# A change to a kernel

A Trainium2 kernel in raw Bass. Each change is traced through the code before it is run; then its result is given, and at the end why.

## The inputs

From the reference program:

~~~python
D_MODEL = 1024
BATCH = 1
SEQ = 1024
DEPTH = 1
DEC_BATCH = 8
DEC_SEQ = 4
PAST_LEN = 4096
PAGE_SIZE = 128
N_HEADS = 8
HEAD_DIM = 64
D_ATTN = N_HEADS * HEAD_DIM
Q_BLOCK = 128
FORGET_BIAS_MIN = 2.0
FORGET_BIAS_MAX = 12.0
D_GMLP = D_MODEL // 2
GMLP_GROUPS = 4
GMLP_GROUP_DIM = D_GMLP // GMLP_GROUPS
CHUNK = 128
N_GROUPS = 4
EXPERTS_PER_GROUP = 4
N_EXPERTS = N_GROUPS * EXPERTS_PER_GROUP
TOP_K = 2
D_EXPERT = D_MODEL // 4
ALPHA = (2.0 * DEPTH) ** 0.25
BETA = (8.0 * DEPTH) ** -0.25
LN_EPS = 1e-5
ADA_SCALE = 0.2
SPLIT_SIZES = (D_ATTN, D_ATTN, D_ATTN, N_HEADS, D_GMLP, D_GMLP, D_MODEL, D_MODEL)
SPLIT_POINTS = tuple(int(s) for s in np.cumsum(SPLIT_SIZES)[:-1])
D_IN = int(sum(SPLIT_SIZES))
kernel_name = 'fox_gmlp_hmoe_deepnorm_adaln_step'
~~~

The reference program's inputs, by name, type and shape:

~~~text
x_prompt: float32 [1, 1024, 1024]
x_sample: float32 [8, 4, 1024]
c_prompt: float32 [1, 1024]
c_sample: float32 [8, 1024]
cache_k: float32 [1, 320, 128, 8, 64]
cache_v: float32 [1, 320, 128, 8, 64]
cache_logf: float32 [1, 320, 128, 8]
page_table: int32 [8, 32]
w_ada: float32 [1, 1024, 6144]
b_ada: float32 [1, 6144]
w_in: float32 [1, 1024, 4616]
b_f: float32 [1, 8]
gmlp_ln_g: float32 [1, 512]
gmlp_ln_b: float32 [1, 512]
w_s: float32 [1, 4, 128, 128]
b_s: float32 [1, 4, 128]
w_attn_out: float32 [1, 512, 1024]
w_gmlp_out: float32 [1, 512, 1024]
w_o: float32 [1, 1024, 1024]
ln1_g: float32 [1, 1024]
ln1_b: float32 [1, 1024]
w_group_router: float32 [1, 1024, 4]
b_group_router: float32 [1, 4]
w_expert_router: float32 [1, 1024, 16]
b_expert_router: float32 [1, 16]
w_exp_gate: float32 [1, 16, 1024, 256]
w_exp_up: float32 [1, 16, 1024, 256]
w_exp_down: float32 [1, 16, 256, 1024]
ln2_g: float32 [1, 1024]
ln2_b: float32 [1, 1024]
~~~

## The kernel

This version passes the check below. Parts that the changes do not touch are left out, as marked.

~~~python
from contextlib import ExitStack
import numpy as np
import concourse.bass as bass
from concourse import mybir
F32 = mybir.dt.float32
I32 = mybir.dt.int32
ALU = mybir.AluOpType
ACT = mybir.ActivationFunctionType
AX = mybir.AxisListType
P = 128
D = 1024
KD = D // P
SEQ = 1024
DEC_B, DEC_S = 8, 4
NS = DEC_B * DEC_S
T = SEQ + NS
PT = SEQ // P
NT = PT + 1
BLK = T // 3
H, HD = 8, 64
DA = H * HD
DG = 512
NGRP = DG // P
PAGES = 32
# ... lines 25 to 27 left out
COL_U = COL_F + H
# ... lines 29 to 36 left out
TILE_ROWS = [P] * PT + [NS]
START = 1
class Chain:
    def __init__(self, eng, sem):
        self.eng, self.sem, self.base, self.n = eng, sem, 0, 0
# ... lines 42 to 46 left out
        self.before, self.per = self.base + self.n, per
# ... lines 48 to 51 left out
class Mem:
# ... lines 53 to 57 left out
    def sem(self, name):
        self.taken.append(self.nc.alloc_semaphore(f"{self.tag}_{name}"))
        return self.taken[-1]
    def sems(self, name, n):
        return [self.sem(f"{name}{i}") for i in range(n)]
    def start(self, sems):
        for sem in sems:
            self.nc.gpsimd.sem_inc(sem, START)
# ... lines 66 to 70 left out
def modulate(nc, io, g, ps):
    with ExitStack() as ctx:
# ... lines 73 to 95 left out
        with nc.Block() as block:
            @block.sync
            def _(sp):
# ... lines 99 to 101 left out
                with sp.Fori(0, 3) as it:
# ... lines 103 to 138 left out
            def _(pe):
# ... lines 140 to 145 left out
                with pe.Fori(0, 3) as it:
# ... lines 147 to 181 left out
            def _(dve):
# ... lines 183 to 187 left out
                with dve.Fori(0, 3) as it:
# ... lines 189 to 197 left out
                mT = ps[:, 3, 0:32 * KD].rearrange("p (r k n) -> p r k n", r=2, n=16)
                nc.vector.tensor_copy(modT[:, 0], mT[:, 0, :, 0:NB]).then_inc(modT_copied, 1)
                nc.vector.tensor_scalar(modT[:, 1], mT[:, 1, :, 0:NB], 1.0, None, ALU.add).then_inc(modT_copied, 1)
# ... lines 201 to 216 left out
def project_in(nc, io, g, ps):
    with ExitStack() as ctx:
        m = Mem(nc, ctx, "pin")
        w = [m.sb(f"w{i}", [P, KD, 512]) for i in range(2)]
        w_f = m.sb("w_f", [P, KD, H])
        bf = m.sb("bf", [H, 1])
        f_x, f_e, f_u, f_l = (m.sb(n, [H, T]) for n in ("f_x", "f_e", "f_u", "f_l"))
        f_one = m.sb("f_one", [H, SEQ])
        logfT, ncumT, logf = m.sb("logfT", [H, T]), m.sb("ncumT", [H, T]), m.sb("logf", [P, NT, H])
# ... lines 226 to 234 left out
        GROUPS = 2 * NT
        USES = GROUPS // 6
        m.start(w_used + free)
        with nc.Block() as block:
            @block.sync
            def _(sp):
                with nc.allow_non_contiguous_dma(reason="eight columns"):
                    sp.dma_start(w_f[:], w_v[:, :, COL_F:COL_F + H]).then_inc(f_in, 16)
                    sp.dma_start(bf[:], io["b_f"].rearrange("a h -> h a")).then_inc(f_in, 16)
                with sp.Fori(0, 2) as it:
# ... lines 245 to 250 left out
            def _(pe):
                pe.wait_ge(f_in, 32)
                for k in range(KD):
                    for j in range(3):
                        last = nc.tensor.matmul(ps[32 * j:32 * j + H, 6, 0:BLK], w_f[:, k, :],
                                                g.hT[:, k, j * BLK:(j + 1) * BLK], start=(k == 0), stop=(k == KD - 1))
                last.then_inc(f_full, 1)
                with pe.Fori(0, 2) as it:
                    for s in range(2):
                        pe.wait_ge(w_in[s], 16 * it + 16)
                        for t in range(NT):
                            n = s * NT + t
                            b, use, rows = n % 6, n // 6, TILE_ROWS[t]
                            pe.wait_ge(free[b], START + it * USES + use)
# ... lines 265 to 269 left out
                for i in range(NGRP):
                    for j in range(3):
                        n = 3 * i + j
                        b = n % 6
                        pe.wait_ge(free[b], START + 2 * USES)
# ... lines 275 to 280 left out
                for r, src in enumerate((logfT, ncumT)):
                    for t in range(NT):
                        rows = TILE_ROWS[t]
                        last = nc.tensor.transpose(ps[0:rows, 7, (r * NT + t) * H:(r * NT + t + 1) * H],
                                                   src[:, t * P:t * P + rows], g.ident[0:H, 0:H])
                last.then_inc(fT_done, 1)
            def evacuate(eng, copy, parity):
                with eng.Fori(0, 2) as it:
                    for n in range(GROUPS):
                        b, use, s, t = n % 6, n // 6, n // NT, n % NT
                        if b % 2 == parity:
                            eng.wait_ge(full[b], it * USES + use + 1)
                            if t == NT - 1:
                                eng.sem_inc(w_used[s], 1)
                            copy(g.z[0:TILE_ROWS[t], bass.ds(it, 1), s, t, :].rearrange("p a n -> p (a n)"),
                                 ps[0:TILE_ROWS[t], b, :]).then_inc(free[b], 1)
            @block.vector
            def _(dve):
# ... lines 299 to 301 left out
                for j in range(3):
                    last = nc.vector.tensor_scalar(f_x[:, j * BLK:(j + 1) * BLK], ps[32 * j:32 * j + H, 6, 0:BLK],
# ... lines 304 to 332 left out
                for r, dst in enumerate((logf, g.ncum)):
                    nc.vector.tensor_copy(dst[:, 0:PT, :], ps[:, 7, r * NT * H:(r * NT + PT) * H]
                                          .rearrange("p (t h) -> p t h", h=H)).then_inc(f_abs, 1)
                    nc.vector.tensor_copy(dst[0:NS, PT, :], ps[0:NS, 7, (r * NT + PT) * H:(r + 1) * NT * H])\
# ... lines 337 to 350 left out
            def _(pool):
                for b in range(6):
                    pool.wait_ge(free[b], START + 2 * USES)
# ... lines 354 to 365 left out
def gmlp(nc, io, g, ps):
    with ExitStack() as ctx:
# ... lines 368 to 382 left out
        with nc.Block() as block:
            @block.sync
            def _(sp):
# ... lines 386 to 392 left out
                with nc.allow_non_contiguous_dma(reason="4x4 corners of w_s, transposed"):
# ... lines 394 to 414 left out
            def _(act):
                for t in range(NT):
                    at = gv[0:TILE_ROWS[t], t, :]
# ... lines 418 to 421 left out
            def _(pe):
# ... lines 423 to 427 left out
                for t in range(NT):
                    rows, b = TILE_ROWS[t], t % 2
# ... lines 430 to 436 left out
            def _(dve):
# ... lines 438 to 445 left out
                for t in range(NT):
                    rows = TILE_ROWS[t]
# ... lines 448 to 450 left out
                for t in range(NT):
                    rows = TILE_ROWS[t]
# ... lines 453 to 459 left out
                def norm(t):
                    rows = TILE_ROWS[t]
# ... lines 462 to 470 left out
                        u = g.uT[:, :, t * P:(t + 1) * P]
                        spt = sp_b[b][:]
                        nc.vector.tensor_tensor(spt, ps[:, 1 + b, :].rearrange("p (g t) -> p g t", g=NGRP), bs[:],
                                                ALU.add).then_inc(sp_free[b], 1)
                    else:
                        u = g.uT[:, :, SEQ:T]
                        spt = sp_b[b][:, :, 0:NS]
                        split = "p g (b s) -> p g b s"
                        nc.vector.tensor_tensor(spt.rearrange(split, s=DEC_S),
                                                ps[:, 1 + b, 0:NGRP * NS].rearrange("p (g b s) -> p g b s", g=NGRP, s=DEC_S),
                                                bs[:, :, 0:DEC_S].unsqueeze(2).to_broadcast([P, NGRP, DEC_B, DEC_S]),
                                                ALU.add).then_inc(sp_free[b], 1)
                    dve.wait_ge(sp_free[b], t // 2 + 1)
                    link(nc.vector.tensor_tensor(u, spt, u, ALU.mult))
                for t in range(NT + 1):
                    if t < NT:
                        norm(t)
                    if t:
                        gate(t - 1)
def attend_prompt(nc, io, g, ps):
    HA = HD + 2
    LAG, NPB = 3, 4
    UNITS = 2 * PT
    QB = 4
    groups, upto = [], {}
    for hh in range(2):
        for which in range(2):
            for half in range(2):
                groups.append(("qk", hh, which, half))
    for u in range(UNITS):
        i = u // 2
        for kb in range(0, i + 1, 4):
            groups.append(("p", u, kb, min(4, i + 1 - kb)))
        upto[u] = len(groups)
    USES = len(groups) // 2
    assert len(groups) % 2 == 0
    with ExitStack() as ctx:
        m = Mem(nc, ctx, "pat")
        qa, ka = m.sb("qa", [P, PT, 2, HA]), m.sb("ka", [P, PT, 2, HA])
        va = m.sb("va", [P, PT, 2 * HD])
        qkT = m.sb("qkT", [HA, 2, 2, SEQ])
        pr = [m.sb(f"pr{i}", [P, SEQ]) for i in range(NPB)]
        prT = [m.sb("prT", [P, PT, QB * P]), g.z[:, 1, 1, 0:PT, :]]
        nmax, rsum = m.sb("nmax", [P, NPB]), m.sb("rsum", [P, NPB])
        cum = m.sb("cum", [P, PT, H])
        one_set, cum_set = m.sem("one_set"), m.sem("cum_set")
        qk_staged, v_staged = m.sem("qk_staged"), m.sem("v_staged")
        t_full, t_free = m.sems("t_full", 2), m.sems("t_free", 2)
        s_full, masked, have_max = m.sems("s_full", 2), m.sem("masked"), m.sem("have_max")
# ... lines 520 to 525 stand in the diff
        m.start(t_full + pv_done + t_free + exped + pv_free)
        with nc.Block() as block:
            @block.gpsimd
            def _(pool):
                nc.gpsimd.memset(qa[:, :, :, HD:HD + 1], 1.0).then_inc(one_set, 1)
# ... lines 531 to 547 stand in the diff
                with pe.Fori(0, H // 2) as it:
                    def group(n):
                        b, use = n % 2, n // 2
                        pe.wait_ge(t_free[b], START + it * USES + use)
                        what, *at = groups[n]
                        if what == "qk":
                            hh, which, half = at
                            for i in range(4):
                                last = nc.tensor.transpose(ps[0:HA, 4 + b, i * P:(i + 1) * P],
                                                           (qa, ka)[which][:, 4 * half + i, hh, :], g.ident[:])
                        else:
                            u, kb, n_kb = at
                            for i in range(n_kb):
                                last = nc.tensor.transpose(ps[:, 4 + b, i * P:(i + 1) * P],
                                                           pr[u % NPB][:, (kb + i) * P:(kb + i + 1) * P], g.ident[:])
                        last.then_inc(t_full[b], 1)
                    def scores(u):
                        i, hh = u // 2, u % 2
                        if u >= 2:
                            pe.wait_ge(exped[(u - 2) % NPB], START + it * PER_BUF + (u - 2) // NPB + 1)
                        else:
                            pe.wait_ge(exped[(u - 2) % NPB], START + it * PER_BUF)
                        for at in range(0, (i + 1) * P, 512):
                            n = min(512, (i + 1) * P - at)
                            last = nc.tensor.matmul(ps[:, 2 * (u % 2) + at // 512, 0:n], qkT[:, hh, 0, i * P:(i + 1) * P],
                                                    qkT[:, hh, 1, at:at + n], start=True, stop=True)
                        last.then_inc(s_full[u % 2], 1)
                    def values(qb):
                        for b, count in enumerate(t_count(it, upto[2 * QB * (qb + 1) - 1])):
                            pe.wait_ge(t_free[b], START + count)
                        pe.wait_ge(v_staged, it + 1)
                        pe.wait_ge(pv_free[qb], START + it)
                        for kb in range(QB * (qb + 1)):
                            q0 = max(0, kb - QB * qb) * P
                            for hh in range(2):
                                last = nc.tensor.matmul(ps[hh * HD:(hh + 1) * HD, 6 + qb, q0:QB * P],
                                                        va[:, kb, hh * HD:(hh + 1) * HD], prT[hh][:, kb, q0:QB * P],
                                                        start=(kb == 0), stop=(kb == QB * (qb + 1) - 1))
                        last.then_inc(pv_done[qb], 1)
                    pe.wait_ge(qk_staged, 4 * it + 4)
                    for n in range(8):
                        group(n)
                    for b, count in enumerate(t_count(it, 8)):
                        pe.wait_ge(t_free[b], START + count)
                    for n in range(UNITS + LAG):
                        if n < UNITS:
                            scores(n)
                        u = n - LAG
                        if u >= 0:
# ... lines 597 to 601 left out
            def copy_group(eng, copy, it, n):
                b, use = n % 2, n // 2
                eng.wait_ge(t_full[b], START + it * USES + use + 1)
# ... lines 605 to 608 left out
                else:
                    u, kb, n_kb = at
                    i, hh = u // 2, u % 2
                    if i < QB:
                        eng.wait_ge(pv_done[1], START + it)
                    else:
                        eng.wait_ge(pv_done[0], START + it + 1)
# ... lines 616 to 618 left out
            def copy_values(eng, copy, it, qb):
                eng.wait_ge(pv_done[qb], START + it + 1)
# ... lines 621 to 623 left out
            def _(dve):
                with dve.Fori(0, H // 2) as it:
# ... lines 626 to 657 left out
            def _(act):
                nc.scalar.preload_act_table(ACT.Exp)
                with act.Fori(0, H // 2) as it:
                    def exps(u):
                        k, keys = u % NPB, (u // 2 + 1) * P
                        act.wait_ge(have_max, it * UNITS + u + 1)
                        if u >= NPB:
                            for b, count in enumerate(t_count(it, upto[u - NPB])):
                                act.wait_ge(t_full[b], START + count)
                        else:
                            for b, count in enumerate(t_count(it, 0)):
                                act.wait_ge(t_full[b], START + count)
# ... lines 670 to 684 left out
def attend_sample(nc, io, g, ps):
    UP, QUADS = 16, 4
    R = H * DEC_S
# ... lines 688 to 690 left out
    with ExitStack() as ctx:
        m = Mem(nc, ctx, "sat")
        table_in_order, table = (m.sb(n, [1, DEC_B * PAGES], I32) for n in ("table_in_order", "table"))
        page_rows = m.sb("page_rows", [P, 2], I32)
        lfT = m.sb("lfT", [P, H, DEC_B * PAGES])
        quad_sum, later = m.sb("quad_sum", [P, H, 2 * UNITS * 2]), m.sb("later", [P, H, 2 * UNITS * 2])
# ... lines 697 to 706 left out
        own_head = m.sb("own_head", [P, H, HD])
# ... lines 708 to 710 left out
        own_seq = m.sb("own_seq", [R, DEC_B, NS])
        row_h = m.sb("row_h", [P, 1])
        row_q, key_q = m.sb("row_q", [R, 1]), m.sb("key_q", [R, DEC_B, NS])
        head_row = m.sb("head_row", [H, R])
        fold = m.sb("fold", [P, R])
        s_new, rsum_new, nmax_new = m.sb("s_new", [R, DEC_B, NS]), m.sb("rsum_new", [R, DEC_B]), m.sb("nmax_new", [R, DEC_B])
        p_newT = m.sb("p_newT", [NS, DEC_B * R])
        q_new, k_new, v_new = (m.sb(n, [NS, DA]) for n in ("q_new", "k_new", "v_new"))
        new_in = m.sem("new_in")
        parts_m, parts_l = m.sb("parts_m", [DEC_B, 9, R]), m.sb("parts_l", [DEC_B, 9, R])
        parts_w = m.sb("parts_w", [DEC_B, 9, R])
        top, total = m.sb("top", [DEC_B, R]), m.sb("total", [DEC_B, R])
        share, share_new = m.sb("share", [P, DEC_B, 2]), m.sb("share_new", [R, DEC_B])
        o_new = m.sb("o_new", [P, 2, HD])
        table_ready = m.sem("table_ready")
        table_in, rows_in, lf_in = m.sem("table_in"), m.sem("rows_in"), m.sems("lf_in", 2)
        pool_own, own = m.sem("pool_own"), m.sem("own")
        lfT_done, lfT_copied = m.sems("lfT_done", 4), m.sem("lfT_copied")
        qk_done, qk_copied, diag_ready = m.sem("qk_done"), m.sem("qk_copied"), m.sem("diag_ready")
        later_ready, consts = m.sem("later_ready"), m.sem("consts")
        staged = m.sems("staged", 2)
        k_in, v_in = m.sems("k_in", 4), m.sems("v_in", 4)
        t_full = [m.sems(f"t_full{e}", 4) for e in range(2)]
        t_copied, kT_used = m.sems("t_copied", 4), m.sems("kT_used", 2)
        s_done, have_max, exped = m.sems("s_done", 2), m.sems("have_max", 2), m.sems("exped", 2)
        prT_done, prT_copied = m.sems("prT_done", 2), m.sems("prT_copied", 2)
        pv_done, o_read, o_masked = m.sems("pv_done", 4), m.sems("o_read", 2), m.sems("o_masked", 2)
        kept, seen = m.sems("kept", 2), m.sem("seen")
        c_pe, c_dve, c_act, shifted = m.sem("c_pe"), m.sem("c_dve"), m.sem("c_act"), m.sem("shifted")
        k_pool = io["cache_k"][0].rearrange("n p h d -> n p (h d)")
        v_pool = io["cache_v"][0].rearrange("n p h d -> n p (h d)")
        n_pool = io["cache_k"].shape[1]
        m.start(t_full[0] + t_full[1] + t_copied + kT_used + s_done + exped + prT_done + pv_done + o_read + kept)
        def pipeline(eng, unit):
            unit(0, 0, None)
            with eng.Fori(0, DEC_B - 1) as b:
                unit(b, 1, (b, 0))
                unit(b + 1, 0, (b, 1))
            unit(DEC_B - 1, 1, (DEC_B - 1, 0))
        with nc.Block() as block:
            @block.sync
            def _(sp):
                sp.dma_start(table_in_order[:], io["page_table"].rearrange("b n -> (b n)").rearrange("(a n) -> a n", a=1))\
                    .then_inc(table_in, 16)
                sp.dma_start(q_new[:], g.q_rows).then_inc(new_in, 16)
                for dst, src in ((k_new, io["new_k_sample"]), (v_new, io["new_v_sample"])):
                    sp.dma_start(dst[:], src[0].rearrange("b s h d -> (b s) (h d)")).then_inc(new_in, 16)
                sp.wait_ge(table_ready, 1)
# ... lines 759 to 765 stand in the diff
                            .then_inc(arrived[pp], 16)
                def keys(b, half, first):
                    pages = page_numbers(b, half, first)
                    for pp in (first, first + 1):
                        for e in range(2):
                            sp.wait_ge(t_full[e][pp], START + 2 * (2 * b + half))
                        load(k_pg, k_pool, pages[4 * (pp - first):], k_in, pp)
                def values(b, half, first):
                    pages = page_numbers(b, half, first)
                    for pp in (first, first + 1):
                        sp.wait_ge(pv_done[pp], START + 2 * b + half)
                        load(v_pg, v_pool, pages[4 * (pp - first):], v_in, pp)
                def unit(b, half, before):
                    for first in (0, 2):
                        keys(b, half, first)
                        if before:
                            values(*before, first)
                pipeline(sp, unit)
                for first in (0, 2):
                    values(DEC_B - 1, 1, first)
            @block.gpsimd
            def _(pool):
                link = Chain(pool, pool_own)
                with nc.allow_non_contiguous_dma(reason="a page's number a partition"):
                    pool.dma_start(page_rows[:], io["page_table"].rearrange("b n -> (b n)").rearrange("(a p) -> p a", p=P))\
                        .then_inc(rows_in, 16)
                pool.wait_ge(table_in, 16)
                nc.gpsimd.tensor_copy(table[:].rearrange("a (u q j) -> a u q j", q=4, j=QUADS),
                                      table_in_order[:].rearrange("a (u j q) -> a u q j", q=4, j=QUADS)).then_inc(table_ready, 1)
                pool.wait_ge(rows_in, 16)
                for a in range(2):
                    pool.indirect_dma_start(lf_pages[:, a, :], None, io["cache_logf"][0].rearrange("n p h -> n (p h)"),
                                            bass.IndirectOffsetOnAxis(page_rows[:, a:a + 1], 0)).then_inc(lf_in[a], 16)
                nc.gpsimd.iota(row[:], pattern=[[0, 1]], base=0, channel_multiplier=1).then_inc(consts, 1)
                nc.gpsimd.iota(own_head[:], pattern=[[1, H], [0, HD]], base=0, channel_multiplier=0,
                               allow_small_or_imprecise_dtypes=True).then_inc(consts, 1)
                nc.gpsimd.iota(key_q[:], pattern=[[0, DEC_B * DEC_B], [1, DEC_S]], base=0, channel_multiplier=0,
                               allow_small_or_imprecise_dtypes=True).then_inc(consts, 1)
                link(nc.gpsimd.affine_select(out=head_row[:], in_=g.ones[0:H, 0:R], compare_op=ALU.is_ge, fill=0.0,
                                             base=0, pattern=[[1, R]], channel_multiplier=-DEC_S))
                nc.gpsimd.affine_select(out=head_row[:], in_=head_row[:], compare_op=ALU.is_ge, fill=0.0,
                                        base=DEC_S - 1, pattern=[[-1, R]], channel_multiplier=DEC_S).then_inc(consts, 1)
                link(nc.gpsimd.memset(own_seq[:], 0.0))
                link(nc.gpsimd.affine_select(out=own_seq[:], in_=own_seq[:], compare_op=ALU.is_ge, fill=NEG, base=0,
                                             pattern=[[-DEC_S, DEC_B], [1, NS]], channel_multiplier=0))
                nc.gpsimd.affine_select(out=own_seq[:], in_=own_seq[:], compare_op=ALU.is_ge, fill=NEG, base=DEC_S - 1,
                                        pattern=[[DEC_S, DEC_B], [-1, NS]], channel_multiplier=0).then_inc(consts, 1)
                nc.gpsimd.memset(q_diag[:], 0.0).then_inc(consts, 1)
                nc.gpsimd.memset(later[:], 0.0).then_inc(consts, 1)
# ... lines 815 to 817 left out
                rep = [P, UP, H, DEC_S]
                def stage(b, half):
                    pool.wait_ge(s_done[half], START + b)
                    pool.sem_inc(seen, 1)
# ... lines 822 to 832 left out
                def keep(b, half):
                    pool.wait_ge(exped[half], START + b + 1)
                    pool.sem_inc(seen, 1)
# ... lines 836 to 839 left out
                with pool.Fori(0, DEC_B - 1) as b:
# ... lines 841 to 845 left out
            def copy_keys(eng, copy, e, b, half, pp):
                u = 2 * b + half
                eng.wait_ge(kT_used[pp % 2], START + 2 * u + pp // 2)
                for j in range(e, QUADS, 2):
                    eng.wait_ge(t_full[e][pp], START + 2 * u + j // 2 + 1)
# ... lines 851 to 853 left out
            def _(pe):
# ... lines 855 to 860 left out
                for a in range(2):
                    pe.wait_ge(lf_in[a], 16)
                    for h0 in range(0, H, 4):
                        b = 2 * a + h0 // 4
                        for h in range(h0, h0 + 4):
                            last = nc.tensor.transpose(ps[:, b, (h - h0) * P:(h - h0 + 1) * P],
                                                       lf_pages[:, a, :].rearrange("n (k h) -> n k h", h=H)[:, :, h],
# ... lines 868 to 871 left out
                def transposes(b, half, pp):
                    u = 2 * b + half
                    pe.wait_ge(k_in[pp], 64 * u + 64)
                    for j in range(QUADS):
# ... lines 876 to 879 left out
                        last.then_inc(t_full[j % 2][pp], 1)
# ... lines 881 to 908 left out
                def values(b, half, pp):
# ... lines 910 to 916 left out
                    last.then_inc(pv_done[pp], 1)
# ... lines 918 to 987 left out
            def _(dve):
# ... lines 989 to 1028 left out
                def own_heads(b, half):
                    dve.wait_ge(pv_done[3], START + 2 * b + half + 1)
# ... lines 1031 to 1033 left out
                    nc.vector.tensor_reduce(o_head[:, bass.ds(2 * b + half, 1), :].rearrange("p a d -> p (a d)"),
                                            o_all[:].rearrange("p (h d) -> p d h", h=H), AX.X, ALU.add)\
# ... lines 1036 to 1087 left out
                for bh in range(2):
                    link(nc.vector.tensor_tensor(o_all[:], ps[:, 4 + bh, :], own_head[:].rearrange("p h d -> p (h d)"),
                                                 ALU.mult))
                    last = nc.vector.tensor_reduce(o_new[:, bh, :], o_all[:].rearrange("p (h d) -> p d h", h=H), AX.X,
# ... lines 1092 to 1121 left out
def mix(nc, io, g, ps, mT):
    KA = DA // P
    with ExitStack() as ctx:
# ... lines 1125 to 1132 left out
        GROUPS = 6
        USES = GROUPS // 2
        m.start(w_used + used + added)
        with nc.Block() as block:
            @block.sync
            def _(sp):
                with sp.Fori(0, KD // 2) as it:
# ... lines 1140 to 1148 left out
            def _(pe):
                with pe.Fori(0, KD // 2) as it:
                    for n in range(GROUPS):
# ... lines 1152 to 1154 left out
                        pe.wait_ge(used[b], START + it * USES + n // 2)
# ... lines 1156 to 1166 left out
            def _(act):
                nc.scalar.preload_act_table(ACT.Sigmoid)
                with act.Fori(0, KD // 2) as it:
                    for n in range(GROUPS):
                        b = n % 2
                        act.wait_ge(full[b], it * USES + n // 2 + 1)
                        if n % 3 == 2:
                            act.sem_inc(w_used[n // 3], 1)
                        act.wait_ge(added[b], START + it * USES + n // 2)
                        nc.scalar.activation(sg[b][:], ps[:, 4 * b:4 * b + 2, 0:BLK], ACT.Sigmoid).then_inc(gated[b], 1)
            @block.vector
            def _(dve):
                with dve.Fori(0, KD // 2) as it:
                    for n in range(GROUPS):
                        b = n % 2
                        dve.wait_ge(gated[b], it * USES + n // 2 + 1)
# ... lines 1183 to 1185 left out
            def _(pool):
                with pool.Fori(0, KD // 2) as it:
                    for n in range(GROUPS):
                        s, j, b = n // 3, n % 3, n % 2
                        pool.wait_ge(used[b], START + it * USES + n // 2 + 1)
                        nc.gpsimd.tensor_tensor(
                            mT[:, bass.ds(2 * it + s, 1), j * BLK:(j + 1) * BLK].rearrange("p a n -> p (a n)"),
# ... lines 1193 to 1199 left out
        for half in range(2):
# ... lines 1201 to 1213 left out
def mixer_out(nc, io, g, ps, mT):
    RW = 32
    with ExitStack() as ctx:
        m = Mem(nc, ctx, "mo")
        w_o = m.sb("w_o", [P, KD, D])
        w_r = m.sb("w_r", [P, KD, RW])
        b_r = m.sb("b_r", [P, NG + NEXP])
        ln_b = m.sb("ln_b", [P, D])
        x_t, r_t, h_t = ([m.sb(f"{n}{i}", [P, D]) for i in range(2)] for n in ("x", "r", "h"))
        hT_t = m.sb("hT", [P, KD, P])
        eps, fold = m.sb("eps", [P, 1]), m.sb("fold", [P, RW])
        part = m.sb("part", [P, P])
        norm = Norm(m, eps, g.ln_g, ln_b)
        w_in, wr_in, wr_zero, rows_in, par_in = (m.sem(n) for n in ("w_in", "wr_in", "wr_zero", "rows_in", "par_in"))
        plus_one, consts = m.sem("plus_one"), m.sem("consts")
        x_in, m_full, m_read, x1_done, h2_done = (m.sems(n, 2) for n in ("x_in", "m_full", "m_read", "x1_done", "h2_done"))
        h2_out = m.sems("h2_out", 2)
        h2T_full, h2T_copied = m.sems("h2T_full", 2), m.sems("h2T_copied", 2)
        part_full, part_copied, logits_full, logits_read = (m.sem(n) for n in ("pf", "pc", "lf", "lr"))
        own, pool_own = m.sem("own"), m.sem("pool_own")
        x_rows = [io["x_prompt"][0, t * P:(t + 1) * P, :] for t in range(PT)] + [io["x_sample"].rearrange("b s d -> (b s) d")]
        def mod(which, t):
            return g.rows[which][0 if t < PT else 1]
        with nc.Block() as block:
            def store_h2(sp, t):
                rows, b = TILE_ROWS[t], t % 2
                sp.wait_ge(h2_done[b], t // 2 + 1)
                sp.dma_start(g.h2_rows[t * P:t * P + rows, :], h_t[b][0:rows, :]).then_inc(h2_out[b], 16)
            @block.sync
            def _(sp):
                sp.dma_start(w_o[:], io["w_o"][0].rearrange("(k p) n -> p k n", p=P)).then_inc(w_in, 16)
                for which, at in (("g1", 2), ("sc2", 4), ("sh2", 3), ("g2", 5)):
                    sp.dma_start(g.rows[which][0], g.ada_rows[0:1, at, :].partition_broadcast(P)
                                 .rearrange("p a n -> p (a n)")).then_inc(rows_in, 16)
                    for b in range(DEC_B):
                        sp.dma_start(g.rows[which][1][b * DEC_S:(b + 1) * DEC_S, :],
                                     g.ada_rows[1 + b:2 + b, at, :].partition_broadcast(DEC_S)
                                     .rearrange("p a n -> p (a n)")).then_inc(rows_in, 16)
                for dst, src in ((g.ln_g, io["ln1_g"]), (ln_b[:], io["ln1_b"])):
                    sp.dma_start(dst, src.partition_broadcast(P).rearrange("p a n -> p (a n)")).then_inc(par_in, 16)
                for dst, src in ((b_r[:, 0:NG], io["b_group_router"]), (b_r[:, NG:], io["b_expert_router"])):
                    sp.dma_start(dst, src.partition_broadcast(P).rearrange("p a n -> p (a n)")).then_inc(par_in, 16)
                sp.wait_ge(wr_zero, 1)
                with nc.allow_non_contiguous_dma(reason="narrow router weights"):
                    for dst, src in ((w_r[:, :, 0:NG], io["w_group_router"]), (w_r[:, :, NG:NG + NEXP], io["w_expert_router"])):
                        sp.dma_start(dst, src[0].rearrange("(k p) n -> p k n", p=P)).then_inc(wr_in, 16)
                for t in range(NT):
                    rows, b = TILE_ROWS[t], t % 2
                    if t >= 2:
                        sp.wait_ge(x1_done[b], t // 2)
                    sp.dma_start(x_t[b][0:rows, :], x_rows[t]).then_inc(x_in[b], 16)
                    if t >= 1:
                        store_h2(sp, t - 1)
                store_h2(sp, NT - 1)
                for b in range(2):
                    sp.wait_ge(h2_out[b], 16 * ((NT + 1 - b) // 2))
# ... lines 1270 to 1286 stand in the diff
                        pe.wait_ge(h2T_copied[half], t)
                        for i in range(4):
                            k = 4 * half + i
# ... lines 1290 to 1313 stand in the diff
                    if t < NT:
                        norm.deviation(nc, act, t, TILE_ROWS[t])
                    if t:
                        rows = TILE_ROWS[t - 1]
                        for half in range(2):
                            act.wait_ge(h2T_full[half], t)
                            act.wait_ge(part_full, t - 1)
                            nc.scalar.copy(hT_t[:, 4 * half:4 * half + 4, 0:rows],
                                           ps[:, 4 + half, :].rearrange("p (k n) -> p k n", k=4)[:, :, 0:rows])\
                                .then_inc(h2T_copied[half], 1)
                        act.wait_ge(part_full, t)
                        act.wait_ge(logits_full, t - 1)
                        nc.scalar.copy(part[:, 0:rows], ps[:, 6, 0:rows]).then_inc(part_copied, 1)
            @block.vector
            def _(dve):
                link = Chain(dve, own)
                dve.wait_ge(rows_in, 16 * 4 * (1 + DEC_B))
                for which in ("g1", "sc2", "g2"):
                    for kind, rows in enumerate((P, NS)):
                        at = g.rows[which][kind][0:rows, :]
                        nc.vector.tensor_scalar(at, at, 1.0, None, ALU.add).then_inc(plus_one, 1)
                link(nc.vector.tensor_reduce(fold[:], g.ident[:].rearrange("p (j r) -> p r j", j=4), AX.X, ALU.add))
                dve.wait_ge(plus_one, 6)
                dve.wait_ge(par_in, 64)
                dve.wait_ge(consts, 2)
                def logits(t):
                    rows = TILE_ROWS[t]
                    dve.wait_ge(logits_full, t + 1)
                    nc.vector.tensor_tensor(g.logits[0:rows, t, :], ps[0:rows, 7, 0:NG + NEXP], b_r[0:rows, :], ALU.add)\
                        .then_inc(logits_read, 1)
                for t in range(NT):
                    rows, b = TILE_ROWS[t], t % 2
                    r = r_t[b]
                    dve.wait_ge(m_full[b], t // 2 + 1)
                    nc.vector.tensor_tensor(r[0:rows, :], ps[0:rows, 2 * b:2 * b + 2, :].rearrange("p a n -> p (a n)"),
                                            mod("g1", t)[0:rows, :], ALU.mult).then_inc(m_read[b], 1)
                    dve.wait_ge(m_read[b], t // 2 + 1)
                    dve.wait_ge(x_in[b], 16 * (t // 2 + 1))
                    link(nc.vector.scalar_tensor_tensor(out=r[0:rows, :], in0=x_t[b][0:rows, :], scalar=ALPHA,
                                                        in1=r[0:rows, :], op0=ALU.mult, op1=ALU.add))
                    norm.variance(nc, link, r, rows)
                    if t:
                        logits(t - 1)
                    norm.apply(nc, dve, link, t, g.x1[0:rows, t, :], r, rows).then_inc(x1_done[b], 1)
                logits(NT - 1)
            @block.gpsimd
            def _(pool):
                link = Chain(pool, pool_own)
                nc.gpsimd.memset(w_r[:], 0.0).then_inc(wr_zero, 1)
                nc.gpsimd.memset(eps[:], EPS).then_inc(consts, 1)
                nc.gpsimd.memset(g.logits[:], 0.0).then_inc(consts, 1)
                pool.wait_ge(plus_one, 6)
                for t in range(NT):
                    rows, b = TILE_ROWS[t], t % 2
                    pool.wait_ge(x1_done[b], t // 2 + 1)
                    pool.wait_ge(h2_out[b], 16 * (t // 2))
                    if t >= 2:
                        for half in range(2):
                            pool.wait_ge(h2T_full[half], t - 1)
                    link(nc.gpsimd.tensor_tensor(h_t[b][0:rows, :], g.x1[0:rows, t, :], mod("sc2", t)[0:rows, :], ALU.mult))
                    nc.gpsimd.tensor_tensor(h_t[b][0:rows, :], h_t[b][0:rows, :], mod("sh2", t)[0:rows, :], ALU.add)\
                        .then_inc(h2_done[b], 1)
SLOT_TILES = (2 * T - NEXP) // P + NEXP
def route(nc, io, g, ps):
    W = NG + NEXP
    with ExitStack() as ctx:
        m = Mem(nc, ctx, "rt")
        sb = m.sb
        valid = sb("valid", [P, NT])
        turn4 = sb("turn4", [P, NT, 4])
        top = sb("top", [P, NT, 1])
        grp, e1, e2 = (sb(n, [P, NT, 4]) for n in ("grp", "e1", "e2"))
        diff, el, tmp = (sb(n, [P, NT, 4]) for n in ("diff", "el", "tmp"))
        picked = sb("picked", [P, NT, NG, EPG])
        p_top, l1, l2, w_sum = (sb(n, [P, NT, 1]) for n in ("p_top", "l1", "l2", "w_sum"))
        pair = [sb(f"pair{i}", [P, NT, NEXP]) for i in range(2)]
        both, place = sb("both", [P, NT, NEXP]), sb("place", [P, NT, NEXP])
        total, tiles, ends, base = (sb(n, [P, NEXP]) for n in ("total", "tiles", "ends", "base"))
        steps, over = sb("steps", [P, NT]), sb("over", [P, NEXP, NT])
        slot_f = sb("slot_f", [P, 2, NT])
        slot_i, slot_lo = sb("slot_i", [P, 2, NT], I32), sb("slot_lo", [P, 2, NT], I32)
        token = sb("token", [P, NT], I32)
        zeros = sb("zeros", [P, SLOT_TILES], I32)
        tile_no, past, owner = sb("tile_no", [1, SLOT_TILES]), sb("past", [1, SLOT_TILES, NEXP]), sb("owner", [1, SLOT_TILES])
        consts, own = m.sem("consts"), m.sem("own")
        shifted, exped, counted, sums_read = m.sem("shifted"), m.sem("exped"), m.sem("counted"), m.sem("sums_read")
        summed = m.sem("summed")
        zeroed, have_slots, scattered, listed = m.sem("zeroed"), m.sem("have_slots"), m.sem("scattered"), m.sem("listed")
        with nc.Block() as block:
            @block.gpsimd
            def _(pool):
                nc.gpsimd.memset(zeros[:], 0).then_inc(consts, 1)
                nc.gpsimd.affine_select(out=valid[:], in_=g.ones[:, 0:NT], compare_op=ALU.is_ge, fill=0.0, base=T - 1,
                                        pattern=[[-P, NT]], channel_multiplier=-1).then_inc(consts, 1)
                nc.gpsimd.iota(turn4[:], pattern=[[0, NT], [-1, 4]], base=4, channel_multiplier=0,
                               allow_small_or_imprecise_dtypes=True).then_inc(consts, 1)
# ... lines 1410 to 1418 left out
                for t in range(NT):
                    for i in range(2):
                        rows = TILE_ROWS[t]
# ... lines 1422 to 1439 left out
            def _(dve):
                link = Chain(dve, own)
                v = nc.vector
                lg = g.logits[:, :, 0:NG]
# ... lines 1444 to 1452 left out
                link(v.tensor_tensor(picked[:], g.logits[:, :, NG:W].rearrange("p t (g e) -> p t g e", g=NG),
# ... lines 1454 to 1500 left out
def experts(nc, io, g, ps):
    KE = DE // P
    LAST = SLOT_TILES // 2 - 1
    with ExitStack() as ctx:
# ... lines 1505 to 1526 left out
        with nc.Block() as block:
            @block.sync
            def _(sp):
                with sp.Fori(0, LAST + 1) as use:
                    for s in range(2):
                        e = sp.value_load(g.tile_expert[0:1, bass.ds(2 * use + s, 1)], min_val=0, max_val=NEXP - 1)
# ... lines 1533 to 1540 left out
            def _(pool):
                with pool.Fori(0, LAST + 1) as use:
                    for s in range(2):
# ... lines 1544 to 1547 left out
                        pool.sem_inc(who_seen, 1)
# ... lines 1549 to 1551 left out
            def _(pe):
# ... lines 1553 to 1590 left out
                with pe.Fori(0, LAST) as use:
# ... lines 1592 to 1609 left out
            def _(dve):
# ... lines 1611 to 1622 left out
                with dve.Fori(0, LAST) as use:
# ... lines 1624 to 1634 left out
            def _(act):
# ... lines 1636 to 1649 left out
                with act.Fori(0, LAST) as use:
# ... lines 1651 to 1661 left out
def combine(nc, io, g, ps):
    with ExitStack() as ctx:
# ... lines 1664 to 1671 left out
        with nc.Block() as block:
            @block.sync
            def _(sp):
                for dst, src in ((ln_g, io["ln2_g"]), (ln_b, io["ln2_b"])):
                    sp.dma_start(dst[:], src.partition_broadcast(P).rearrange("p a n -> p (a n)")).then_inc(par_in, 16)
                for t in range(NT):
                    rows, b = TILE_ROWS[t], t % 2
# ... lines 1679 to 1683 left out
            def _(pool):
                nc.gpsimd.memset(eps[:], EPS).then_inc(eps_set, 1)
                def gather(t):
                    rows, b = TILE_ROWS[t], t % 2
# ... lines 1688 to 1694 left out
                for t in range(NT):
                    rows, b = TILE_ROWS[t], t % 2
# ... lines 1697 to 1707 left out
            def _(act):
                def weigh(t):
                    rows, b = TILE_ROWS[t], t % 2
# ... lines 1711 to 1716 left out
                for t in range(NT):
                    if t + 1 < NT:
                        weigh(t + 1)
                    norm.deviation(nc, act, t, TILE_ROWS[t])
            @block.vector
            def _(dve):
                link = Chain(dve, own)
                dve.wait_ge(par_in, 32)
                for t in range(NT):
                    rows, b = TILE_ROWS[t], t % 2
# ... lines 1727 to 1736 left out
def hybrid_decoder_step(nc, inputs, outputs):
    io = {**inputs, **outputs}
    g = Shared()
    with ExitStack() as ctx:
# ... lines 1741 to 1748 left out
        ps = ctx.enter_context(nc.psum_tensor("ps", [P, 8, 512], F32))
        g.ident, g.before, g.causal = (m.sb(name, [P, P]) for name in ("ident", "before", "causal"))
        g.after, g.ones = m.sb("after", [P, 4 * P]), m.sb("ones", [P, 4 * P])
        g.ncum, g.ncum_new = m.sb("ncum", [P, NT, H]), m.sb("ncum_new", [H, NS])
# ... lines 1753 to 1766 left out
        g.logits, g.weight = m.sb("logits", [P, NT, NG + NEXP]), m.sb("weight", [P, 2, NT])
# ... lines 1768 to 1770 left out
        with ExitStack() as m_ctx:
            mT = Mem(nc, m_ctx, "m").sb("mT", [P, KD, T])
            mix(nc, io, g, ps, mT)
# ... lines 1774 to 1780 left out
            mixer_out(nc, io, g, ps, mT)
        route(nc, io, g, ps)
        experts(nc, io, g, ps)
        combine(nc, io, g, ps)
OUTPUTS = {
    "y_prompt": (1, SEQ, D), "y_sample": (DEC_B, DEC_S, D),
    "new_k_prompt": (1, 1, SEQ, H, HD), "new_v_prompt": (1, 1, SEQ, H, HD), "new_logf_prompt": (1, 1, SEQ, H),
    "new_k_sample": (1, DEC_B, DEC_S, H, HD), "new_v_sample": (1, DEC_B, DEC_S, H, HD),
    "new_logf_sample": (1, DEC_B, DEC_S, H), "new_gmlp_v_sample": (1, DEC_B, DEC_S, DG),
# ... lines 1790 to 1801 left out
~~~

## The check

Each version is built for the chip and then run in the instruction-level simulator with its race detector on. The run must end, and the outputs must be finite and agree with the reference within bounds. A version can fail by a data race, a semaphore race, a deadlock, NaN or inf, wrong values, a read of memory that it has not written, or a refusal by the build. The simulator fills memory that was never written with NaN and refuses most reads of bytes that still belong to an earlier tile.

## Change 1, to the kernel above

~~~diff
--- before.py
+++ after.py
@@ -520,6 +520,7 @@
         exped = m.sems("exped", NPB)
         have_recip, scaled = m.sem("have_recip"), m.sems("scaled", NPB)
         pv_done, pv_free = m.sems("pv_done", 2), m.sems("pv_free", 2)
+        seen = m.sem("seen")
         PER_BUF = UNITS // NPB
         def t_count(it, n):
             return [it * USES + (n + 1) // 2, it * USES + n // 2]
@@ -531,17 +532,25 @@
                 nc.gpsimd.memset(ka[:, :, :, HD + 1:HA], 1.0).then_inc(one_set, 1)
                 nc.gpsimd.tensor_scalar(cum[:], g.ncum[:, 0:PT, :], -1.0, None, ALU.mult).then_inc(cum_set, 1)
                 pool.wait_ge(cum_set, 1)
-                with pool.Fori(0, H // 2) as it:
-                    for b in range(2):
-                        pool.wait_ge(t_full[b], START + it * USES)
-                    heads = "p t (h d) -> p t h d"
+                heads = "p t (h d) -> p t h d"
+                def stage_qk(it):
                     for dst, at in ((qa, 0), (ka, 1)):
                         nc.gpsimd.tensor_copy(dst[:, :, :, 0:HD], g.z[:, 0, at, 0:PT, bass.ds(it * 2 * HD, 2 * HD)]
                                               .rearrange(heads, h=2)).then_inc(qk_staged, 1)
                     nc.gpsimd.tensor_copy(ka[:, :, :, HD], g.ncum[:, 0:PT, bass.ds(2 * it, 2)]).then_inc(qk_staged, 1)
                     nc.gpsimd.tensor_copy(qa[:, :, :, HD + 1], cum[:, :, bass.ds(2 * it, 2)]).then_inc(qk_staged, 1)
-                    pool.wait_ge(pv_done[1], START + it)
+                def stage_v(it):
                     nc.gpsimd.tensor_copy(va[:], g.z[:, 1, 0, 0:PT, bass.ds(it * 2 * HD, 2 * HD)]).then_inc(v_staged, 1)
+                stage_qk(0)
+                stage_v(0)
+                with pool.Fori(0, H // 2 - 1) as it:
+                    for b in range(2):
+                        pool.wait_ge(t_full[b], START + it * USES + 4)
+                    pool.sem_inc(seen, 1)
+                    stage_qk(it + 1)
+                    pool.wait_ge(pv_done[1], START + it + 1)
+                    pool.sem_inc(seen, 1)
+                    stage_v(it + 1)
             @block.tensor
             def _(pe):
                 pe.wait_ge(one_set, 2)
@@ -759,7 +768,8 @@
                 def page_numbers(b, half, pp):
                     return nc.values_load_multi_w_load_instructions(
                         table[0:1, bass.ds((2 * b + half) * UP + 4 * pp, 8)], engines=(mybir.EngineType.SP,), min_val=0,
-                        max_val=n_pool - 1)[1]
+                        max_val=n_pool - 1,
+                        skip_runtime_bounds_check_because="the table names pages of the pool")[1]
                 def load(dst, src, pages, arrived, pp):
                     for j in range(QUADS):
                         sp.dma_start(dst[:, 4 * pp + j, :], src[bass.ds(pages[j], 1)].rearrange("a p n -> (a p) n"))\
@@ -1270,17 +1280,17 @@
             @block.tensor
             def _(pe):
                 pe.wait_ge(w_in, 16)
-                def product(t):
+                def product(t, half):
                     rows, b = TILE_ROWS[t], t % 2
                     if t >= 2:
                         pe.wait_ge(m_read[b], t // 2)
-                    for half in range(2):
-                        for k in range(KD):
-                            last = nc.tensor.matmul(ps[0:rows, 2 * b + half, :], mT[:, k, t * P:t * P + rows],
-                                                    w_o[:, k, half * 512:(half + 1) * 512], start=(k == 0),
-                                                    stop=(k == KD - 1))
-                    last.then_inc(m_full[b], 1)
-                def route(t):
+                    for k in range(KD):
+                        last = nc.tensor.matmul(ps[0:rows, 2 * b + half, :], mT[:, k, t * P:t * P + rows],
+                                                w_o[:, k, half * 512:(half + 1) * 512], start=(k == 0),
+                                                stop=(k == KD - 1))
+                    if half:
+                        last.then_inc(m_full[b], 1)
+                def transpose_h2(t):
                     rows, b = TILE_ROWS[t], t % 2
                     pe.wait_ge(h2_done[b], t // 2 + 1)
                     for half in range(2):
@@ -1290,24 +1300,36 @@
                             last = nc.tensor.transpose(ps[:, 4 + half, i * P:i * P + rows],
                                                        h_t[b][0:rows, k * P:(k + 1) * P], g.ident[0:rows, 0:rows])
                         last.then_inc(h2T_full[half], 1)
+                def route(t):
+                    rows = TILE_ROWS[t]
                     for half in range(2):
                         pe.wait_ge(h2T_copied[half], t + 1)
-                    pe.wait_ge(wr_in, 32)
                     pe.wait_ge(part_copied, t)
                     for k in range(KD):
                         j = k % 4
                         last = nc.tensor.matmul(ps[RW * j:RW * j + RW, 6, 0:rows], w_r[:, k, :], hT_t[:, k, 0:rows],
                                                 start=(k < 4), stop=(k >= 4))
                     last.then_inc(part_full, 1)
+                def add_quarters(t):
+                    rows = TILE_ROWS[t]
                     pe.wait_ge(part_copied, t + 1)
                     pe.wait_ge(logits_read, t)
                     nc.tensor.matmul(ps[0:rows, 7, 0:RW], part[:, 0:rows], fold[:], start=True, stop=True)\
                         .then_inc(logits_full, 1)
-                for t in range(NT + 1):
-                    if t < NT:
-                        product(t)
+                product(0, 0)
+                product(0, 1)
+                product(1, 0)
+                pe.wait_ge(wr_in, 32)
+                for t in range(NT):
+                    if t + 1 < NT:
+                        product(t + 1, 1)
+                    transpose_h2(t)
+                    if t + 2 < NT:
+                        product(t + 2, 0)
+                    route(t)
                     if t:
-                        route(t - 1)
+                        add_quarters(t - 1)
+                add_quarters(NT - 1)
             @block.scalar
             def _(act):
                 for t in range(NT + 1):
~~~

### Trace

1. Hunks in order.
 - `attend_prompt`, semaphores: adds `seen`.
 - `attend_prompt`, Pool: the staging loop becomes `stage_qk` and `stage_v`, called once with 0 and then in `Fori(0, H // 2 - 1)` for `it + 1`. It touches `qa`, `ka`, `va`, `qk_staged`, `v_staged`, and waits on `t_full` and `pv_done[1]`.
 - `attend_sample`, SP: `page_numbers` gains the keyword `skip_runtime_bounds_check_because`.
 - `mixer_out`, PE: `product` is split by `half`. The old `route` becomes `transpose_h2`, `route` and `add_quarters`, and the loop is software-pipelined. It touches PSUM banks 0-3, 4-5, 6 and 7, `m_full`, `h2T_full`, `part_full`, `logits_full`, and the waits on `m_read`, `h2_done`, `h2T_copied`, `wr_in`, `part_copied`, `logits_read`.

2. Are the counts right in the prompt staging? The groups are 8 "qk" ones. Per `hh`, i = 0..3 adds one group each and i = 4..7 adds two each, so 12 per head and 24 for both. The total is 32 and USES = 16. Groups 0..7 give four increments to each `t_full[b]`, so `START + it * USES + 4` is reached exactly when all "qk" transposes of trip `it` have completed on both banks.

3. Can `stage_qk(it + 1)` overwrite `qa` or `ka` while PE reads them? For it = 0 Pool waits for t_full = 1 + 0 + 4 = 5 on both semaphores. The increment sits on the last transpose of each group, and the Trainium skill's tensor engine page has matmuls complete in program order, so every "qk" read is past. The other printed use of `qa` and `ka` is none: `scores` reads `qkT`. For it = 2, the last trip, the wait is 1 + 32 + 4 = 37, and the staging is for head pair 3. The overwrite is ordered.

4. Does PE still receive its counts? `qk_staged` gets four increments per call: 4 from `stage_qk(0)`, then 8, 12, 16, against `pe.wait_ge(qk_staged, 4 * it + 4)`. `v_staged` gets 1 up to 4 against `it + 1`. Trip 3 of PE is served by Pool trip 2. No cycle appears: Pool's wait for t_full asks for transposes of trip `it`, whose staging came in the preceding trip or before the loop.

5. Is `va` safe? `stage_v(it + 1)` follows `pool.wait_ge(pv_done[1], START + it + 1)`. On PE `values(1)` of trip `it` is the last reader if qb 0 is issued before it; the issuing lines (597 to 601) are left out. `copy_group`'s waits, `pv_done[1]` for i < QB and `pv_done[0]` of the same trip otherwise, are consistent with qb 0 first. The first staging needs no wait, since nothing has read `va` yet. Sources are `g.z[:, 0, 0 or 1]` and `g.z[:, 1, 0]`, while `prT[1]` is `g.z[:, 1, 1]`, which is disjoint. Where `copy_values` writes is left out.

6. `seen` is incremented by `pool.sem_inc(seen, 1)` and no printed line of this function waits on it; it can block nothing. The passing kernel's `attend_sample` uses another semaphore of that name under another tag. `bass.ds(0, 2 * HD)` with a plain 0 is an ordinary slice.

7. The keyword in `page_numbers` alters a bounds check only; `max_val` stays. How the builder takes the keyword is not printed, so nothing rests on it.

8. `mixer_out`, PE order by hand, NT = 9: product(0,0), product(0,1), product(1,0), wait `wr_in`. Trip 0: product(1,1), transpose_h2(0), product(2,0), route(0). Trip 1: product(2,1), transpose_h2(1), product(3,0), route(1), add_quarters(0). Trip 8: transpose_h2(8), route(8), add_quarters(7); then add_quarters(8). So logits of tile t are now formed after the transposes of tile t + 1.

9. Products: product(2,0) in trip 0 waits `m_read[0]` for 1, given by DVE's first tile after `m_full[0]` = 1. Its `then_inc` fires only for half 1, so `m_full` rises once a tile after both halves. Banks 2b and 2b+1 are each guarded by the wait.

10. Does ACT fit the new order? ACT trip t waits h2T_full = t, part_full = t - 1, copies `hT_t`, then waits part_full = t and logits_full = t - 1. For ACT trip 2: h2T_full = 2 from transpose_h2(1), part_full = 1 from route(0), then part_full = 2 from route(1), then logits_full = 1 from add_quarters(0). add_quarters(0) needs part_copied = 1, from ACT trip 1, whose `logits_full` wait is for 0. ACT against PE alone closes, and bank 6 is guarded by `pe.wait_ge(part_copied, t)`.

11. Does DVE fit it? Its loop is outside the diff. Per tile it does `m_full`, the residual, `norm.variance`, then `if t: logits(t - 1)`, and only afterwards `norm.apply(...).then_inc(x1_done[b], 1)`. At t = 1, `logits(0)` runs `dve.wait_ge(logits_full, 1)`.
 - logits_full = 1 comes only from add_quarters(0), which on PE stands after transpose_h2(1).
 - transpose_h2(1) begins with `pe.wait_ge(h2_done[1], 1)`.
 - h2_done[1] = 1 comes from Pool's tile 1, after `pool.wait_ge(x1_done[1], 1)`.
 - x1_done[1] = 1 comes from DVE's `norm.apply` for t = 1, which is queued behind `logits(0)`.
 The ring is DVE, PE, Pool, DVE. Each wait is held by an in-order instruction stream, so none can be passed.

12. Could another increment break the ring? `logits_full` is incremented only in `add_quarters`; `h2_done` only by Pool's loop; `x1_done` only by `norm.apply`. All three start at 0, with no `m.start` printed in `mixer_out`. At the stall logits_full = 0, h2_done[1] = 0, x1_done[1] = 0. In the old order `route(0)` held the logits matmul and needed only h2_done[0], so DVE's wait could be met before tile 1 was applied. No timing changes the new dependency.

13. Operands of the moved matmuls are unchanged: `part` with `fold` to bank 7, `w_r` with `hT_t` to bank 6. `wr_in` is waited on before the first `route`. Nothing illegal is introduced there.

14. Weighing: the prompt staging closes by the `START + it * USES + 4` and `pv_done[1]` waits on the printed lines, so no earlier fault is expected from it. The ring in `mixer_out` at tile 1 is certain on every schedule. The expected result is that the run stops there with DVE, PE and Pool waiting on one another for ever, before any output of the later stages.

Verdict before the run: it deadlocks (chance of passing: 2 in 100).

### Result

The version deadlocked.

~~~text
DeadlockException: Deadlock detected!
simulate(): machine quiescent with 11 timeline(s) still parked — deadlock:
  Core 0: DVE waits for PE, PE waits for PL, PL waits for DVE.
  The program has branches, so an instruction said to be still to come may never run.
  Core 0: DVE is stuck at I-6008 (TensorTensor, kernel.py:1364): mo_lf (Sem135) is 0 and must be >= 1. PE I-5586 (Matmult, kernel.py:1317) would add 1, but comes 27 instructions after I-5554, where PE is stuck; 8 more instructions would add to it.
  Core 0: PE is stuck at I-5554 (EventSemaphore, just before kernel.py:1300): mo_h2_done1 (Sem126) is 0 and must be >= 1. PL I-6165 (TensorTensor, kernel.py:1396) would add 1, but comes 2 instructions after I-6162, where PL is stuck; 3 more instructions would add to it.
  Core 0: PL is stuck at I-6162 (EventSemaphore, just before kernel.py:1395): mo_x1_done1 (Sem124) is 0 and must be >= 1. DVE I-6014 (TensorScalarPtr, kernel.py:1222) would add 1, but comes 3 instructions after I-6008, where DVE is stuck; 3 more instructions w
~~~

## Trying a fix

Step 11's ring: DVE (I-6008) on mo_lf, PE (I-5554) on mo_h2_done1, Pool (I-6162) on mo_x1_done1, each 0, needing 1. A repair must issue `add_quarters(t - 1)` before `transpose_h2(t)`; delaying `logits` until after `norm.apply` alone still blocks the next `norm.variance`.

~~~diff
--- before.py
+++ after.py
@@ -1324,10 +1324,10 @@
                     if t + 1 < NT:
                         product(t + 1, 1)
+                    if t:
+                        add_quarters(t - 1)
                     transpose_h2(t)
                     if t + 2 < NT:
                         product(t + 2, 0)
                     route(t)
-                    if t:
-                        add_quarters(t - 1)
                 add_quarters(NT - 1)
             @block.scalar
~~~

`add_quarters(t - 1)` now needs `part_copied` = t from ACT trip t, served by `route(t - 1)` and DVE's variance of tile t, both earlier. `logits(t - 1)` can then finish before `norm.apply` of tile t. `logits_read` = t - 1 comes from the preceding DVE tile. No count changes, and `product(t + 1, 1)` still stands between routing and the quarter sum. A later fault may be hidden, though the stages after `mixer_out` are unchanged. Chance of passing: 92 in 100.

The patched version passed the check.

The run confirms the patch (the patched version was not run on a chip). It cures the ring but takes back part of the new order: the quarter sum of tile t - 1 no longer follows the transposes of tile t. "A repair must issue" is too strong: DVE could read `logits` later, past the next `norm.variance`. Both that order and what the try says of `norm.variance` and ACT rest on left-out `Norm` lines.

## Why change 1 failed

The deciding rule comes from the code and the message: an engine stuck at a wait does not reach its later increments. No printed increment breaks the ring, so a chip would hang too; not run.

Before the change, the logits matmul of tile 0 sat in the old `route(0)`, which asked for no h2 tile later than 0.

The trace in hindsight. The trace's forecast was right, by the right cause. Step 11 decided it, and step 12's zeros hold.

Step 12 is false in "needed only h2_done[0]": the old `route(0)` also waited on `h2T_copied`, `wr_in`, `part_copied` and `logits_read`. The ring is unaffected, since none of these needs tile 1's h2.

Step 3 is false in "The other printed use of `qa` and `ka` is none": the memsets of `qa` and `ka` are printed too; they stand before the loop.

Step 5 rested on left-out lines for the order of `values` and the writes of `copy_values`. Step 7 left the builder's keyword open; the patched version keeps both the keyword and the new prompt staging and passed, so the check accepts them together.

To carry over. When one engine's work is software-pipelined so that a result for tile t now follows a wait for tile t + 1, check each consumer engine's order: a consumer that waits for tile t's result before producing, itself or through another engine, the tile t + 1 input that is waited for closes a ring.
